# A change to a kernel

A Trainium2 kernel in Tile. Each change is traced through the code before it is run; then its result is given, and at the end why.

## The inputs

From the reference program:

~~~python
D_MODEL = 2048
BATCH = 1
SEQ = 256
DEPTH = 2
CTX_LEN = 256
GRID_W = 64
D_MIX = D_MODEL
HEAD_DIM = 128
ATTN_W = D_MIX // 2
N_HEADS = ATTN_W // HEAD_DIM
N_KV_HEADS = 2
GQA_GROUP = N_HEADS // N_KV_HEADS
KV_W = N_KV_HEADS * HEAD_DIM
POOL_W = D_MIX // 4
POOL_WINDOWS = (2, 4, 8, 16)
POOL_GROUPS = len(POOL_WINDOWS)
POOL_GC = POOL_W // POOL_GROUPS
FOURIER_W = D_MIX - ATTN_W - POOL_W
FOURIER_GROUPS = 4
FOURIER_GC = FOURIER_W // FOURIER_GROUPS
OFF_Q = 0
OFF_K = OFF_Q + ATTN_W
OFF_V = OFF_K + KV_W
OFF_POOL = OFF_V + KV_W
OFF_FOURIER = OFF_POOL + POOL_W
OFF_GATE = OFF_FOURIER + FOURIER_W
IN_W = OFF_GATE + D_MIX
Q_BLOCK = 128
ROPE_THETA = 10000.0
AXIS_ROT = HEAD_DIM // 2
EPS = 1e-6
DEPTH_2 = 1
D_MIX_2 = D_MODEL
GM_WIDTH = D_MIX_2 // 2
LRU_WIDTH = D_MIX_2 - GM_WIDTH
CHUNK = 128
GM_HEADS = 8
GM_HEAD_DIM = GM_WIDTH // GM_HEADS
LRU_HEADS = 8
LRU_BLOCK = LRU_WIDTH // LRU_HEADS
LRU_CONV = 4
LRU_C = 8.0
FFN_MULT = 3
D_FF = FFN_MULT * D_MODEL
def setup_inputs(seed=0):
    out = dict(first_inputs(seed))
    for name, value in second_inputs(seed + 1).items():
        if name != "x":
            out[name + "_2"] = value
    return out
def setup_inputs(seed=0):
    import zlib
    import numpy as np
    out = dict(_drawn_inputs(seed))
    spreads = {}
    factors = {'ctx': 3.182,
     'ada_b': 5.725,
     'norm_g': 8.0,
     'q_norm_g': 8.0,
     'k_norm_g': 8.0,
     'pool_scale': 8.0,
     'gm_v_g_2': 3.728,
     'gm_v_b_2': 21.489,
     'lru_ba_2': 24.499,
     'lru_bx_2': 8.0,
     'ffn_conv_b_2': 4.719}
    for name, (base, spread) in spreads.items():
        noise = np.random.default_rng([zlib.crc32(name.encode()), seed]).standard_normal(out[name].shape)
        drawn = base * np.exp(spread * noise) if base else spread * noise
        out[name] = __import__('jax').numpy.asarray(drawn.astype(out[name].dtype))
    for name, factor in factors.items():
        out[name] = (out[name] * factor).astype(out[name].dtype)
    return out
~~~

## The kernel

This version passes the check below. Parts that the changes do not touch are left out, as marked.

~~~python
from collections import deque
from contextlib import ExitStack, nullcontext
from functools import partial
import concourse.bass as bass
import concourse.tile as tile
from concourse import mybir
F32 = mybir.dt.float32
F32R = mybir.dt.float32r
AF = mybir.ActivationFunctionType
ALU = mybir.AluOpType
AX = mybir.AxisListType
PSUM = bass.MemoryType.PSUM
DRAM = bass.MemoryType.DRAM
P = 128
D = 2048
KT = D // P
NX = 256
NT = 512
IN_W = 4608
DFF = 6144
EPS = 1e-6
LN_EPS = 1e-5
WINDOWS = (2, 4, 8, 16)
def f(ap):
    return ap.bitcast(F32)
class Kern:
    def __init__(self, ctx, tc, a, out):
        self.tc, self.nc, self.a, self.out = tc, tc.nc, a, out
        self.pg = ctx.enter_context(tc.tile_pool(name="pg", bufs=1))
        self.ps = ctx.enter_context(tc.tile_pool(name="ps", bufs=1, space=PSUM))
        self.dr = ctx.enter_context(tc.tile_pool(name="dr", bufs=1, space=DRAM))
        self.q_slot = 0
        self.halves = {}
        self.queue, self.active = deque(), []
        self.slot, self.start_rate, self.start_acc, self.spent = 0, 0.5, 0.0, 0.0
        self.nacc = 0
        self.late = self.hot = False
    def A(self, name, dt=F32, shape=(P, 512)):
        return self.pg.tile(list(shape), dt, tag="A", bufs=48, name=name)
    def B(self, name, dt=F32, shape=(P, 512)):
        return self.pg.tile(list(shape), dt, tag="B", bufs=12, name=name)
    def C(self, name, dt=F32, shape=(P, 512)):
        return self.pg.tile(list(shape), dt, tag="C", bufs=8, name=name)
    def S(self, name, dt=F32, shape=(P, 512)):
        return self.pg.tile(list(shape), dt, tag="S", bufs=7, name=name)
    def half(self, name, i):
        if i % 2 == 0:
            self.halves[name] = self.C(name)
        return self.halves[name][:, (i % 2) * 256:(i % 2 + 1) * 256]
    def E(self, name, shape=(P, 512)):
        return self.pg.tile(list(shape), F32, tag="E", bufs=2, name=name)
    def one(self, name, shape, dt=F32, bufs=1):
        return self.pg.tile(list(shape), dt, tag=name, bufs=bufs, name=name)
    def small(self, name, shape):
        return self.pg.tile(list(shape), F32, tag="sm%d" % shape[-1], bufs=6 if shape[-1] < 64 else 2, name=name)
    BANKS = {"acc": 4, "misc": 3, "ada": 1}
    def bank(self, tag, name):
        return self.ps.tile([P, 512], F32, tag=tag, bufs=self.BANKS[tag], name=name)
    def accs(self, n, ring=None):
        if ring is None:
            ring = ["acc"] * 4 + (["ada"] if self.late else [])
        r = [self.bank(ring[(self.nacc + i) % len(ring)], "acc") for i in range(n)]
        self.nacc += n
        return r
    def misc(self, name="misc"):
        return self.bank("misc", name)
    def _issue(self, kind, src, nk, width):
        if kind == "page":
            raw = self.B("apage")
        else:
            raw = self.pg.tile([P, 1024], F32, tag="wraw", bufs=5, name="wraw")
        dst = raw[:, :width]
        if nk > 1:
            dst = dst.rearrange("p (k c) -> p k c", k=nk)
            src = src.rearrange("(k p) c -> p k c", p=P)
        self.nc.sync.dma_start(dst, src)
        return raw
    def _split(self, raw, width):
        hi = self.pg.tile([P, 1024], F32R, tag="whi", bufs=3, name="whi")
        lo = self.pg.tile([P, 1024], F32R, tag="wlo", bufs=3, name="wlo")
        with self.tc.high_priority() if self.hot else nullcontext():
            self.split(hi[:, :width], lo[:, :width], raw[:, :width])
        return hi, lo
    def execute(self, steps, ahead=3):
        plan = [r for st in steps for r in st[0]]
        ready = []
        p = nsplit = live = 0
        for reqs, fn in steps:
            n = len(reqs)
            if not n:
                fn()
                continue
            while len(ready) < min(len(plan), p + n + max(ahead, 2 * n)):
                ready.append(self._issue(*plan[len(ready)]))
            while nsplit < len(ready) and (plan[nsplit][0] != "w" or live < 3):
                if plan[nsplit][0] == "w":
                    ready[nsplit] = self._split(ready[nsplit], plan[nsplit][3])
# ... lines 98 to 104 left out
        self.flush()
    def defer(self, fn, *args):
        self.queue.append((fn, args))
    def rate(self, r):
        self.start_rate, self.start_acc = r, 0.0
    def _advance(self, item):
        try:
            item[0] = self.slot + next(item[1])
        except StopIteration:
            self.active.remove(item)
    def tick(self):
        self.slot += 1
        for item in list(self.active):
            if item[0] <= self.slot:
                self._advance(item)
        self.start_acc = min(self.start_acc + self.start_rate, 4.0)
        while self.start_acc >= 1.0 and self.queue and len(self.active) < 4:
            self.start_acc -= 1.0
            fn, args = self.queue.popleft()
            g = fn(*args)
            if g is not None:
# ... lines 126 to 128 left out
    def flush(self):
        self.until(lambda: not (self.queue or self.active))
    def until(self, cond):
        for _ in range(10000):
            if cond():
                return
            self.tick()
        raise RuntimeError("tasks that never end")
    def spend(self, us):
        self.spent += us
        while self.spent >= 1.25:
            self.spent -= 1.25
            self.tick()
    @staticmethod
    def mix_in(main, bg, first=0, per=1.0):
        out, bg, acc = [], list(bg), 0.0
        for i, st in enumerate(main):
            out.append(st)
            if i >= first:
                acc += per
                while acc >= 1.0 and bg:
                    out.append(bg.pop(0))
                    acc -= 1.0
        return out, bg
    def chunks(self, ncols, ks):
        kc = 1024 // ncols
        return [ks[i:i + kc] for i in range(0, len(ks), kc)]
    def req(self, w, c0, ncols, ch):
        return "w", w[ch[0] * P:(ch[-1] + 1) * P, c0:c0 + ncols], len(ch), len(ch) * ncols
    def mm3(self, out, lhi, llo, rhi, rlo, start, stop):
        mm = self.nc.tensor.matmul
        mm(out, lhi, rhi, start=start, stop=False)
        mm(out, lhi, rlo, start=False, stop=False)
        mm(out, llo, rhi, start=False, stop=stop)
    def proj_steps(self, w, c0, ncols, ks, body, merge):
        chs = self.chunks(ncols, ks)
        groups = [[ch] for ch in chs[:-merge]] + [chs[-merge:]]
        def step(i, chs, *ws):
            terms = [(k, kk * ncols, hi, lo) for ch, (hi, lo) in zip(chs, ws) for kk, k in enumerate(ch)]
            body(terms, i == 0, i == len(groups) - 1)
        return [([self.req(w, c0, ncols, ch) for ch in g], partial(step, i, g)) for i, g in enumerate(groups)]
    def proj_fm(self, w, c0, ncols, ks, hi, lo, n, evac, tags=None, merge=None):
        per = 512 // n
        nt = ncols // P
        banks = []
        def body(terms, first, last):
            if first:
                banks.extend(self.accs(nt // per, tags))
            for t in range(nt):
                b, i = divmod(t, per)
                dst = banks[b][:, i * n:(i + 1) * n]
                for x, (k, o, whi, wlo) in enumerate(terms):
                    cs = slice(o + t * P, o + (t + 1) * P)
                    self.mm3(dst, whi[:, cs], wlo[:, cs], hi(k), lo(k), first and x == 0 and i == 0,
                             last and x == len(terms) - 1 and i == per - 1)
                if last and i == per - 1:
                    evac(b, banks[b])
                self.spend(len(terms) * 3 * n / 2400.0)
        return self.proj_steps(w, c0, ncols, ks, body, merge or (2 if ncols == 1024 and tags is None else 1))
    def proj_tm(self, w, c0, ncols, ks, hi, lo, ntok, evac, tags=None, merge=None):
        nh = ncols // 512
        banks = []
        def body(terms, first, last):
            if first:
                banks.extend(self.accs(nh * ntok, tags))
            for h in range(nh):
                for t in range(ntok):
                    ps = banks[h * ntok + t]
                    for x, (k, o, whi, wlo) in enumerate(terms):
                        cs = slice(o + h * 512, o + (h + 1) * 512)
                        self.mm3(ps, hi(k)[:, t * P:(t + 1) * P], lo(k)[:, t * P:(t + 1) * P], whi[:, cs], wlo[:, cs],
                                 first and x == 0, last and x == len(terms) - 1)
                    if last:
                        evac(t, h, ps)
                    self.spend(len(terms) * 3 * 512 / 2400.0)
        return self.proj_steps(w, c0, ncols, ks, body, merge or (2 if ncols == 1024 and tags is None else 1))
    def split(self, hi, lo, src):
        self.nc.scalar.copy(hi, src)
        self.nc.vector.tensor_tensor(lo, src, f(hi), ALU.subtract)
    def ada_round(self, l, f0, n):
        w = self.a["ada_w"]
        kp = 512 // n
        kc = max(2, kp)
        st = {}
        def step(k0, *ws):
            nc = self.nc
            if k0 == 0:
                st["ps"] = self.bank("ada", "ada_ps")
            for kk in range(0, kc, 2):
                for j in range(4):
                    k = kk + j // 2
                    o = k % kp * n
                    nc.tensor.matmul(st["ps"][32 * j:32 * j + 32, :n], self.cstat[:, k0 + k, :],
                                     ws[k // kp * 2 + j % 2][:, o:o + n],
                                     start=k0 + kk == 0, stop=k0 + kk == KT - 2, tile_position=(0, 32 * j))
            if k0 + kc == KT:
                self.ada_sb = self.S("ada_sb")
                nc.scalar.copy(self.ada_sb[:, :n], st["ps"][:, :n])
        return [([("page", w[l, k * P:(k + kp) * P, c0:c0 + n], kp, 512)
                  for k in range(k0, k0 + kc, kp) for c0 in (f0, D + f0)], partial(step, k0)) for k0 in range(0, KT, kc)]
    def ada_finish(self, l, f0, n):
        nc = self.nc
        nb = n // P
        sb = self.ada_sb
        tp = self.misc("ada_t")
        for b in range(nb):
            nc.tensor.transpose(tp[:, b * P:(b + 1) * P], sb[:, b * P:(b + 1) * P], self.ident)
        tv = tp[:, :n].rearrange("p (b j m) -> p b j m", b=nb, m=32)
        ad = self.ad[l]
        t0 = f0 // P
        for i in range(2):
            s = slice(i * KT + t0, i * KT + t0 + nb)
            nc.vector.tensor_tensor(ad[:, s, :], tv[:, :, i, 0:2],
                                    self.adab[l][:, s].unsqueeze(2).to_broadcast([P, nb, 2]), ALU.add)
# ... lines 243 to 246 left out
    def ada_span(self, l, c0, nm):
        w = self.a["ada_w"]
        acc = []
        def step(k0, wt):
            nc = self.nc
            if k0 == 0:
                acc.append(self.E("acc0"))
                if nm == 2:
                    acc.append(self.bank("ada", "acc1"))
            for k in (k0, k0 + 1):
                x = wt[:, (k - k0) * 512:(k - k0 + 1) * 512]
                for m in range(nm):
                    cm = self.silu_c[:, m * 16 + k:m * 16 + k + 1]
                    if k == 0:
                        nc.vector.tensor_scalar(acc[m], x, cm, None, ALU.mult)
                    else:
                        nc.vector.scalar_tensor_tensor(acc[m], x, cm, acc[m], ALU.mult, ALU.add)
            if k0 == KT - 2:
                sums = []
                for m in range(nm):
                    sums.append(self.S("ada_acc"))
                    nc.scalar.copy(sums[m], acc[m])
                self.defer(self.ada_sum, l, c0, sums)
        return [([("raw", w[l, k * P:(k + 2) * P, c0:c0 + 512], 2, 1024)],
                 partial(step, k)) for k in range(0, KT, 2)]
    def ada_sum(self, l, c0, sums):
# ... lines 273 to 276 left out
        ps = self.misc("ada_ps")
# ... lines 278 to 288 left out
        t0 = c0 // P
        bias = self.adab[l][:, t0:t0 + 4].rearrange("p (j b) -> p b j", j=2)
        for m in range(nm):
            o = ad[:, t0:t0 + 4, m].rearrange("p (j b) -> p b j", j=2)
            nc.vector.tensor_tensor(o, tv[:, :, 2 * m:2 * m + 2, 0], bias, ALU.add)
        if 16 <= t0 < 32:
            ng = self.col("norm_g", l * 16 + t0 - 16, 4).unsqueeze(2).to_broadcast([P, 4, 2])
            nc.vector.scalar_tensor_tensor(self.gs[l][:, t0 - 16:t0 - 12, :], ad[:, t0:t0 + 4, :], 1.0, ng,
                                           ALU.add, ALU.mult)
    def col(self, name, i0=0, n=1):
        o = self.cmap[name] + i0
        return self.cols[:, o:o + n]
    def setup(self):
# ... lines 302 to 319 left out
        self.silu_c = th
        self.cstat = self.E("cstat", shape=(P, KT, 32))
        nc.vector.memset(self.cstat, 0.0)
        for m in range(2):
# ... lines 324 to 329 left out
    def columns(self, q, group):
        for _ in self.columns_later(q, group):
            pass
# ... lines 333 to 347 left out
    def dft_consts(self):
        nc, a = self.nc, self.a
        q = nc.gpsimd
        self.cn = self.C("cn", shape=(P, 2, 256))
        self.sn = self.C("sn", shape=(P, 2, 256))
        self.rcnt = self.one("rcnt", [P, 4, 16])
        self.ccsc = self.C("ccsc", shape=(P, 256))
        q.dma_start(self.ccsc, a["k_ccsc"])
        q.dma_start(self.rcnt, a["k_rcnt"].partition_broadcast(P))
        q.dma_start(self.cn, a["k_cn"].rearrange("(t p) m -> p t m", p=P))
        q.dma_start(self.sn, a["k_sn"].rearrange("(t p) m -> p t m", p=P))
    def setup_late(self):
# ... lines 360 to 370 left out
        for g in groups:
            self.defer(self.columns_later, q, g)
    def rope_consts(self, l):
        nc, a = self.nc, self.a
        q = nc.gpsimd
# ... lines 376 to 381 left out
        for n, sc in (("q", scale), ("k", 1.0)):
# ... lines 383 to 394 left out
            self.tab[n], self.gb[n] = t, g
    def mix_consts(self, l):
        nc, a = self.nc, self.a
        q = nc.gpsimd
# ... lines 399 to 415 left out
    def rstd_small(self, out, ss, n):
        nc = self.nc
        nc.vector.tensor_scalar(out, ss, 1.0 / n, EPS, ALU.mult, ALU.add)
        nc.gpsimd.tensor_tensor(out, out, self.nhalf[:, :out.shape[-1]], ALU.pow)
    def token_sums(self, sq, nt):
        s = self.misc("ssum")
        for t in range(nt):
            self.nc.tensor.matmul(s[:, t:t + 1], sq[:, t * P:(t + 1) * P], self.ones[:, 0:1], start=True, stop=True)
        return s[:, :nt]
    def rstd_col(self, sq, nt, n):
        s = self.token_sums(sq, nt)
        col = self.small("rs_col", (P, 4))[:, :nt]
        self.rstd_small(col, s, n)
        return col
    def rstd_tokens(self, sq, nt, n):
        return self.bcast_cols(self.rstd_col(sq, nt, n), nt)
    def bcast_cols(self, col, nt):
        nc = self.nc
        r = self.misc("rbc")
        for t in range(nt):
            b = self.small("bcw", (P, P))
            if t % 2:
                nc.scalar.activation(b, self.ident, AF.Copy, scale=col[:, t:t + 1])
            else:
                nc.vector.tensor_scalar(b, self.ident, col[:, t:t + 1], None, ALU.mult)
            nc.tensor.matmul(r[:, t * P:(t + 1) * P], self.ones, b, start=True, stop=True)
        return r
    def load_x(self):
        nc, a = self.nc, self.a
        xs = (a["x"][0], a["ctx"][0])
        ssp = self.one("ssp", [P, 4, 4])
        rs = self.one("rs0", [P, 4])
        xt = [[], [], [], []]
        for j in range(4):
            for t in range(4):
                x = self.A("xt")
                nc.sync.dma_start(x, xs[t // 2][(t % 2) * P:(t % 2 + 1) * P, j * 512:(j + 1) * 512])
                junk = self.S("junk")
                nc.scalar.activation(junk, x, AF.Square, accum_out=ssp[:, t, j:j + 1])
                xt[j].append(x)
        for k in range(KT):
            tp = self.misc("xT")
            for t in range(4):
                nc.tensor.transpose(tp[:, t * P:(t + 1) * P], xt[k // 4][t][:, k % 4 * P:(k % 4 + 1) * P], self.ident)
            self.xT.append(self.A("xT"))
            nc.vector.tensor_copy(self.xT[k], tp)
        ss = self.one("ss0", [P, 4])
        nc.vector.tensor_reduce(ss, ssp, axis=AX.X, op=ALU.add)
        self.rstd_small(rs, ss, D)
        rb = self.bcast_cols(rs, 4)
        self.rb0 = self.E("rb0")
        nc.scalar.copy(self.rb0, rb)
    def h_layer0(self, k):
        hi, lo = self.A("hhi", F32R), self.A("hlo", F32R)
        for m in range(2):
            s = slice(m * 256, (m + 1) * 256)
            self.modulate(0, k, m, self.rb0[:, s], hi[:, s], lo[:, s])
        self.h.append((hi, lo))
    def modulate(self, l, k, m, rb, hi, lo):
        nc = self.nc
        y = self.S("xn")
        sh = self.ad[l][:, k, m:m + 1]
        nc.vector.scalar_tensor_tensor(y[:, :256], self.xT[k][:, m * 256:(m + 1) * 256], self.gs[l][:, k, m:m + 1], rb,
                                       ALU.mult, ALU.mult)
        nc.scalar.activation(hi, y[:, :256], AF.Identity, bias=sh)
        nc.vector.scalar_tensor_tensor(lo, y[:, :256], sh, f(hi), ALU.add, ALU.subtract)
    def end_startup(self):
        self.hot = True
        self.in_order.__exit__(None, None, None)
    def spill_x(self, ks):
        if 0 in ks:
            self.xd = self.dr.tile([D, NT], F32, name="xd")
        dep = mybir.DependencyInfo(mybir.DependencyClass.Sync, mybir.DependencyReason.DATA)
        for k in ks:
            ins = self.nc.sync.dma_start(self.xd[k * P:(k + 1) * P, :], self.xT[k])
            self.tc.add_manual_dep(getattr(ins, "ins", ins), self.fin, dep, reason="after the startup's loads")
    def Q(self, name):
        return self.A(name) if self.l == 0 else self.B(name)
    def qk_post(self, n, t, y, nh):
        nc = self.nc
        w = nh * P
        z = self.S("qz")
        yv = y[:, :w].rearrange("p (h d) -> p h d", h=nh)
        zv = z[:, :w].rearrange("p (h d) -> p h d", h=nh)
        nc.scalar.activation(z[:, :w], y[:, :w], AF.Square)
        ss = self.small("qss", (P, 4))[:, :nh]
        nc.vector.tensor_reduce(ss, zv, axis=AX.X, op=ALU.add)
        rs = self.small("qrs", (P, 4))[:, :nh]
        self.rstd_small(rs, ss, P)
        nc.vector.tensor_tensor(yv, yv, rs.unsqueeze(2).to_broadcast([P, nh, P]), ALU.mult)
        if t >= 2:
            nc.gpsimd.tensor_tensor(yv, yv, self.gb[n].unsqueeze(1).to_broadcast([P, nh, P]), ALU.mult)
            return
        tab = self.tab[n]
        z5 = z[:, :w].rearrange("p (h x s i) -> p h x s i", h=nh, x=2, s=2)
        y5 = y[:, :w].rearrange("p (h x s i) -> p h x s i", h=nh, x=2, s=2)
        sv = tab[:, 1, t].rearrange("p (x s i) -> p x s i", x=2, s=2)
        for s in range(2):
            nc.vector.tensor_tensor(z5[:, :, :, s, :], y5[:, :, :, 1 - s, :],
                                    sv[:, :, s, :].unsqueeze(1).to_broadcast([P, nh, 2, 32]), ALU.mult)
        nc.vector.tensor_tensor(yv, yv, tab[:, 0, t].unsqueeze(1).to_broadcast([P, nh, P]), ALU.mult)
        nc.vector.tensor_tensor(y[:, :w], y[:, :w], z[:, :w], ALU.add)
    def evac_kv(self, t, ps):
        nc = self.nc
        y = self.Q("kq")
        nc.scalar.copy(y[:, 0:256], ps[:, 0:256])
        nc.scalar.copy(self.v[t // 2][:, t % 2, :], ps[:, 256:512])
        self.defer(self.k_tail, t, y)
    def k_tail(self, t, y):
        nc = self.nc
        self.qk_post("k", t, y, 2)
        yield 10
        tp = self.misc("kTp")
        for h in range(2):
            nc.tensor.transpose(tp[:, h * P:(h + 1) * P], y[:, h * P:(h + 1) * P], self.ident)
        for h in range(2):
            nc.scalar.copy(self.kT[h][:, t * P:(t + 1) * P], tp[:, h * P:(h + 1) * P])
        self.nk += 1
        self.q_slot = self.slot
    def evac_q(self, g, t, ps):
        y = self.Q("qq")
        self.nc.scalar.copy(y, ps)
        self.defer(self.q_tail, g, t, y)
    def q_tail(self, g, t, y):
        nc = self.nc
        self.qk_post("q", t, y, 4)
        yield 10
        tp = self.misc("qTp")
        for h in range(4):
            nc.tensor.transpose(tp[:, h * P:(h + 1) * P], y[:, h * P:(h + 1) * P], self.ident)
        qT = self.B("qT")
        nc.scalar.copy(qT, tp)
        self.qT[g, t] = qT
    def attention(self, g, t, h):
        nc = self.nc
        while (g, t) not in self.qT or self.nk < 4 or self.slot < self.q_slot + 2:
            yield 1
        k0, nk = (0, 512) if t < 2 else (256, 256)
        sc = self.misc("sc")
        nc.tensor.matmul(sc[:, :nk], self.qT[g, t][:, h * P:(h + 1) * P], self.kT[g][:, k0:k0 + nk], start=True, stop=True)
        mx = self.small("mx", (P, 1))
        nc.vector.tensor_reduce(mx, sc[:, :nk], axis=AX.X, op=ALU.max, negate=True)
# ... lines 558 to 560 left out
        rc = self.small("rc", (P, 1))
        nc.vector.reciprocal(rc, sm)
        nc.vector.tensor_scalar(p[:, :nk], p[:, :nk], rc, None, ALU.mult)
        yield 3
        tp = self.misc("pTp")
        for c in range(nk // P):
            nc.tensor.transpose(tp[:, c * P:(c + 1) * P], p[:, c * P:(c + 1) * P], self.ident)
        pT = self.S("pT")
        nc.scalar.copy(pT[:, :nk], tp[:, :nk])
        yield 2
        o = self.misc("pv")
        for c in range(nk // P):
            nc.tensor.matmul(o[:, :P], self.v[(k0 // P + c) // 2][:, c % 2, g * P:(g + 1) * P], pT[:, c * P:(c + 1) * P],
                             start=c == 0, stop=c == nk // P - 1)
        nc.vector.tensor_copy(self.mixed(g * 4 + h)[:, t * P:(t + 1) * P], o[:, :P])
    def pool_branch(self, gi, src, n):
        nc = self.nc
        us = []
        for s in range(n // 256):
            u = self.Q("pu")
            nc.gpsimd.memset(u[:, 0:8], 0.0)
            nc.gpsimd.memset(u[:, 264:272], 0.0)
            nc.scalar.copy(u[:, 8:264], src[:, s * 256:(s + 1) * 256])
            us.append(u)
        self.defer(self.pool_tail, gi, us, n)
    def pool_tail(self, gi, us, n):
        nc = self.nc
        win = WINDOWS[gi]
        res = self.S("pooled")
        for s, u in enumerate(us):
            cur, half = u, 1
            lo, hi = 0, 272
            while half < win:
                nw = self.S("pw_")
                a, b = (1, 0) if half == 1 else (half // 2, half // 2)
                lo, hi = lo + a, hi - b
                nc.gpsimd.tensor_tensor(nw[:, lo:hi], cur[:, lo - a:hi - a], cur[:, lo + b:hi + b], ALU.add)
                cur = nw
                half *= 2
            r = res[:, s * 256:(s + 1) * 256]
            nc.vector.scalar_tensor_tensor(r, cur[:, 8:264], 1.0 / win, u[:, 8:264], ALU.mult, ALU.subtract)
            for e, t in ((0, 0), (8, 248)):
                nc.vector.tensor_tensor(r[:, t:t + 8], cur[:, 8 + t:16 + t], self.rcnt[:, gi, e:e + 8], ALU.mult)
                nc.vector.tensor_tensor(r[:, t:t + 8], r[:, t:t + 8], u[:, 8 + t:16 + t], ALU.subtract)
        yield 10
        y = self.misc("poolmm")
        nc.tensor.matmul(y[:, :n], self.pw[:, gi, :], res[:, :n], start=True, stop=True)
        nc.scalar.activation(self.mixed(8 + gi)[:, :n], y[:, :n], AF.Copy, scale=self.col("pool_scale", self.l * 4 + gi))
    def fourier_branch(self, gi, src, n):
        u = self.mixed(12 + gi)
        self.nc.scalar.copy(u[:, :n], src)
        self.defer(self.fourier_tail, gi, u, n)
    def fourier_tail(self, gi, u, n):
        nc = self.nc
        yield 2
        for i in range(n // 256):
            zp = self.misc("fz")
            for t in range(2):
                nc.tensor.matmul(zp[:, t * 256:(t + 1) * 256], u[:, (i * 2 + t) * P:(i * 2 + t + 1) * P],
                                 self.ab[gi // 2][:, gi % 2, :], start=True, stop=True)
            z = self.S("fzs", shape=(P, 2, 256))
            nc.vector.tensor_copy(z.rearrange("p a b -> p (a b)"), zp)
            yield 3
            y = self.misc("fy")
            for t in range(2):
                nc.tensor.matmul(y[:, :256], z[:, t, 0:P], self.cn[:, t, :], start=t == 0, stop=False)
                nc.tensor.matmul(y[:, :256], z[:, t, P:2 * P], self.sn[:, t, :], start=False, stop=t == 1)
            nc.scalar.copy(self.mixed(12 + gi)[:, i * 256:(i + 1) * 256], y[:, :256])
    def gate(self, j, src, n):
        nc = self.nc
        t = self.S("th")
        nc.scalar.activation(t[:, :n], src, AF.Tanh, scale=0.5)
        nc.vector.scalar_tensor_tensor(t[:, :n], t[:, :n], 1.0, src, ALU.add, ALU.mult)
        m = self.mixed(j)[:, :n]
        nc.vector.scalar_tensor_tensor(m, t[:, :n], 0.5, m, ALU.mult, ALU.mult)
    def layer0(self):
        nc, a = self.nc, self.a
        w_in, w_out = a["w_in"][0], a["w_out"][0]
        self.nh = 0
        self.h, self.mix, self.qT, self.pr = [], [None] * KT, {}, {}
        def mixed(j):
            if self.mix[j] is None:
                self.mix[j] = self.A("mix")
            return self.mix[j]
        self.mixed = mixed
        hi = lambda k: self.h[k][0]
        lo = lambda k: self.h[k][1]
        ks = list(range(KT))
        fm = lambda c0, n, evac, **kw: self.proj_fm(w_in, c0, n, ks, hi, lo, NT, evac, **kw)
        pool = lambda b: (lambda t, ps: self.pool_branch(b + t, ps, NT))
        kvc, pc = self.chunks(512, ks), self.chunks(256, ks)
        kv = self.proj_tm(w_in, 1024, 512, ks, hi, lo, 4, lambda t, h, ps: self.evac_kv(t, ps))
        p01 = fm(1536, 256, pool(0), tags=["misc", "misc"])
        steps = []
        side, done = [], 0
        for size in [256] * 7 + [128] * 2:
            m, left = self.mix_in(self.ada_round(0, done * P, size), side[:-1], per=0.8)
            steps += m + left + side[-1:] + [([], partial(self.ada_finish, 0, done * P, size))]
            if done == 4:
                steps.append(([], partial(self.rope_consts, 0)))
            new = done + size // P
            steps += [([], partial(self.h_layer0, k)) for k in range(done, new)]
            side = [st for st, ch in list(zip(p01, pc)) + list(zip(kv, kvc)) if done <= ch[-1] < new]
            done = new
            if done == 12:
                steps.append(([], self.kv_alloc))
        ada = []
        for l, first, last in ((0, 4096, 6144), (1, 0, 4096)):
            for c0 in range(first, last, 512):
                ada += self.ada_span(l, c0, 2)
        for c0 in range(4096, 5120, 512):
            ada += self.ada_span(1, c0, 1)
        later = lambda fn, *args: ([], partial(self.defer, fn, *args))
        flush = [([], self.flush)]
        main = [([], partial(self.spill_x, range(16))), ([], self.end_startup), later(self.mix_consts, 0)] + side
        for g in range(2):
            main += self.proj_tm(w_in, g * 512, 512, ks, hi, lo, 4, lambda t, h, ps, g=g: self.evac_q(g, t, ps))
            main += [later(self.attention, g, t, h) for t in range(4) for h in range(4)]
        main.append(([], self.setup_late))
        main += fm(2048, 512, lambda t, ps: self.fourier_branch(t, ps, NT))
        main += fm(2048 - 256, 256, pool(2))
        order = list(range(8, 16)) + list(range(8))
        def prod(j):
            ph, pl = self.A("phi", F32R), self.A("plo", F32R)
            self.split(ph, pl, self.mix[j])
            self.pr[j] = (ph, pl)
        prods = [([], partial(prod, j)) for j in order]
        for g in (2, 3, 0, 1):
            if g == 0:
                main += flush
            gate = fm(2560 + g * 512, 512, lambda t, ps, g=g: self.gate(g * 4 + t, ps, NT))
            if g == 1:
                gate, _ = self.mix_in(gate, prods[:12], per=2.0)
            main += gate
        main += prods[12:]
        def reload(g):
            for k in range(g * 4, g * 4 + 4):
                self.xT[k] = self.A("xT")
                nc.gpsimd.dma_start(self.xT[k], self.xd[k * P:(k + 1) * P, :])
        def resid(k, ps, ms):
            xT = self.xT[k]
            for i, m in enumerate(ms):
                s = slice(m * 256, (m + 1) * 256)
                nc.vector.scalar_tensor_tensor(xT[:, s], ps[:, i * 256:(i + 1) * 256], self.ad[0][:, 32 + k, m:m + 1],
                                               xT[:, s], ALU.mult, ALU.add)
            if k == 0:
                self.sqa = self.E("sqa")
            s = slice(ms[0] * 256, (ms[-1] + 1) * 256)
            self.sum_sq(self.sqa[:, s], xT[:, s], k == 0)
        def evac(g, b, ps):
            resid(g * 4 + b, ps, (0, 1))
        def evac_half(m, b, ps):
            for j in range(2):
                resid(12 + b * 2 + j, ps[:, j * 256:(j + 1) * 256], (m,))
        for g in range(3):
            main.append(([], partial(reload, g)))
            main += self.proj_fm(w_out, g * 512, 512, order, lambda k: self.pr[k][0], lambda k: self.pr[k][1], NT,
                                 partial(evac, g))
            if g == 1:
                main += [([], partial(self.rope_consts, 1)), later(self.mix_consts, 1)]
        main.append(([], partial(reload, 3)))
        for m in (1, 0):
            s = slice(m * 256, (m + 1) * 256)
            main += self.proj_fm(w_out, 1536, 512, order, lambda k, s=s: self.pr[k][0][:, s],
                                 lambda k, s=s: self.pr[k][1][:, s], NX, partial(evac_half, m))
            main.append(later(self.h_layer1, m))
        n_proj = sum(1 for st in main if st[0]) - 12
        out, acc, done = [], 0.0, 0
        for st in main:
            out.append(st)
            if st[0]:
                acc += len(ada) / n_proj
                while done < len(ada) and done < acc:
                    out.append(ada[done])
                    done += 1
        return steps + out + ada[done:]
    def kv_alloc(self):
        self.kT = [self.B("kT") for _ in range(2)]
        self.v = [self.B("v", shape=(P, 2, 256)) for _ in range(2)]
        self.nk = 0
    def sum_sq(self, acc, x, first):
        nc = self.nc
        if first:
            nc.scalar.activation(acc, x, AF.Square)
            return
        n = x.shape[-1]
        sq = self.S("sqt")
        nc.scalar.activation(sq[:, :n], x, AF.Square)
        nc.gpsimd.tensor_tensor(acc, acc, sq[:, :n], ALU.add)
    def h_layer1(self, m):
        nc = self.nc
        s = slice(m * 256, (m + 1) * 256)
        yield 3
        col = self.rstd_col(self.sqa[:, s], 2, D)
        yield 2
        rb = self.bcast_cols(col, 2)
        for k in range(KT):
            self.modulate(1, k, m, rb[:, :256], self.pr[k][0][:, s], self.pr[k][1][:, s])
            if k % 2:
                yield 1
        self.nh += 1
    def begin_layer1(self):
        self.l = 1
        self.late = True
        self.qT = {}
        self.kv_alloc()
        self.mixed = lambda j: self.xT[j][:, 256:512]
        self.h = self.pr
    def layer1(self):
        nc, a = self.nc, self.a
        w_in, w_out = a["w_in"][1], a["w_out"][1]
        ks = list(range(KT))
        hi = lambda k: self.h[k][0][:, 0:256]
        lo = lambda k: self.h[k][1][:, 0:256]
        later = lambda fn, *args: ([], partial(self.defer, fn, *args))
        steps = [([], self.begin_layer1)]
        for m in (1, 0):
            sl = slice(m * 256, (m + 1) * 256)
            steps.append(([], lambda m=m: self.until(lambda: self.nh >= 2 - m)))
            steps += self.proj_tm(w_in, 1024, 512, ks, lambda k, s=sl: self.h[k][0][:, s], lambda k, s=sl: self.h[k][1][:, s],
                                  2, lambda t, h, ps, m=m: self.evac_kv(m * 2 + t, ps))
        main = []
        for g in range(2):
            main += self.proj_tm(w_in, g * 512, 512, ks, hi, lo, 2, lambda t, h, ps, g=g: self.evac_q(g, t, ps))
            main += [later(self.attention, g, t, h) for t in range(2) for h in range(4)]
        def evac_pf(b, ps):
            for j in range(2):
                i = b * 2 + j
                if i < 4:
                    self.pool_branch(i, ps[:, j * 256:(j + 1) * 256], NX)
                else:
                    self.fourier_branch(i - 4, ps[:, j * 256:(j + 1) * 256], NX)
        def evac_g(g, b, ps):
            for j in range(2):
                i = g * 8 + b * 2 + j
                self.gate(i, ps[:, j * 256:(j + 1) * 256], NX)
                self.split(self.h[i][0][:, 256:512], self.h[i][1][:, 256:512], self.mixed(i))
        main += self.proj_fm(w_in, 1536, 1024, ks, hi, lo, NX, evac_pf)
        for g in (1, 0):
            if g == 0:
                main.append(([], self.flush))
            main += self.proj_fm(w_in, 2560 + g * 1024, 1024, ks, hi, lo, NX, partial(evac_g, g))
        ada = []
        for c0 in range(5120, 6144, 512):
            ada += self.ada_span(1, c0, 1)
        main, ada = self.mix_in(main, ada, first=20, per=0.6)
        steps += main + ada
        order = list(range(8, 16)) + list(range(8))
        def evac(g, b, ps):
            for j in range(2):
                k = g * 8 + b * 2 + j
                x = self.xT[k][:, 0:256]
                nc.vector.scalar_tensor_tensor(x, ps[:, j * 256:(j + 1) * 256], self.ad[1][:, 32 + k, 0:1], x,
                                               ALU.mult, ALU.add)
                self.after_layer1(k)
        def begin_out():
            sq = self.E("sq1")
            self.sqx, self.sqy = sq[:, 0:256], sq[:, 256:512]
        steps += [([], begin_out), later(self.block2_consts)]
        for g in range(2):
            steps += self.proj_fm(w_out, g * 1024, 1024, order, lambda k: self.h[k][0][:, 256:512],
                                  lambda k: self.h[k][1][:, 256:512], NX, partial(evac, g))
        return steps
    def after_layer1(self, k):
        nc = self.nc
        x = self.xT[k][:, 0:256]
        fg = self.col("final_norm_g", k)
        nc.vector.tensor_scalar(self.xT[k][:, 256:512], x, fg, None, ALU.mult)
        self.sum_sq(self.sqx, x, k == 0)
        self.sum_sq(self.sqy, self.xT[k][:, 256:512], k == 0)
        h = self.S("h2")
        nc.vector.tensor_scalar(h[:, :256], self.xT[k][:, 256:512], self.col("norm1_g", k), None, ALU.mult)
        hi, lo = self.h[k]
        self.split(hi[:, 0:256], lo[:, 0:256], h[:, :256])
# ... lines 835 to 858 left out
    def block2_consts(self):
# ... lines 860 to 862 left out
        T = lambda n: self.one("spl_" + n, [P, 8])
# ... lines 864 to 912 left out
    def block2(self):
        nc, a = self.nc, self.a
        w_in, w_out = a["w_in_2"][0], a["w_out_2"][0]
        ks = list(range(KT))
        hi = lambda k: self.h[k][0][:, 0:256]
        lo = lambda k: self.h[k][1][:, 0:256]
        self.xr, self.yl, self.ym = [None] * 8, [None] * 8, [None] * 8
        self.vt, self.yh, self.h3 = {}, {}, []
        later = lambda fn, *args: ([], partial(self.defer, fn, *args))
        def begin():
            sqp = self.E("sqp")
            self.sqm, self.sql = sqp[:, 0:256], sqp[:, 256:512]
        steps = [([], self.flush), later(self.block2_rstd), later(begin), ([], partial(self.rate, 0.8))]
# ... lines 926 to 934 left out
        def begin_out():
            self.sq2 = self.E("sq2")[:, 0:256]
            self.x2d = self.dr.tile([NX, D], F32, name="x2d")
        steps.append(([], begin_out))
        def evac(g, b, ps):
            for j in range(2):
                self.resid2(g * 8 + b * 2 + j, ps[:, j * 256:(j + 1) * 256])
# ... lines 942 to 944 left out
        def end():
            yield 8
            rb = self.rstd_tokens(self.sq2, 2, D)
            self.r3b = self.E("r3b", shape=(P, 256))
            nc.vector.tensor_copy(self.r3b, rb[:, :256])
        steps.append(later(end))
        return steps
    def scaled(self, name, ps, r):
        x = self.S(name)
        self.nc.vector.tensor_tensor(x.rearrange("p (j t) -> p j t", j=2), ps.rearrange("p (j t) -> p j t", j=2),
                                     r.unsqueeze(1).to_broadcast([P, 2, 256]), ALU.mult)
        return x
    def lru_front(self, b, ps):
        x = self.scaled("xl", ps, self.r12b)
        for j in range(2):
            self.defer(self.lru_conv, b * 2 + j, x[:, j * 256:(j + 1) * 256])
    def lru_conv(self, i, x):
        nc = self.nc
        y = self.half("xr", i)
        cw = lambda w: self.col("lru_conv_w", w * 8 + i)
        nc.scalar.activation(y, x, AF.Identity, scale=cw(3), bias=self.col("lru_conv_b", i))
        for d in (1, 2, 3):
            nc.vector.scalar_tensor_tensor(y[:, d:], x[:, :256 - d], cw(3 - d), y[:, d:], ALU.mult, ALU.add)
        self.xr[i] = y
# ... lines 969 to 990 left out
    def lru_scan(self, i):
        nc = self.nc
        th, a, b = self.xT[i][:, 0:256], self.xT[8 + i][:, 0:256], self.xr[i]
        nc.scalar.activation(th, th, AF.Sqrt, scale=-1.0)
        nc.gpsimd.tensor_tensor(b, b, th, ALU.mult)
        nc.vector.tensor_tensor_scan(th, a, b, 0.0, ALU.mult, ALU.add)
    def lru_out(self, b, ps):
        g = self.scaled("gl", ps, self.r12b)
        self.nc.scalar.activation(g, g, AF.Gelu_apprx_tanh)
        for j in range(2):
            self.defer(self.lru_gate, b * 2 + j, g[:, j * 256:(j + 1) * 256])
    def lru_gate(self, i, g):
        nc = self.nc
        y = self.xT[i][:, 0:256]
        nc.vector.tensor_tensor(y, y, g, ALU.mult)
        self.yl[i] = y
        self.sum_sq(self.sql, y, i == 0)
    def evac_v(self, t, h, ps):
        nc = self.nc
        v = self.C("vt")
        nc.scalar.activation(v, ps, AF.Gelu_apprx_tanh, scale=self.r12[:, t:t + 1])
        self.vt[t, h] = v
    def layernorm_v(self, t):
        nc = self.nc
        st = self.small("bst", (P, 12))
# ... lines 1016 to 1027 left out
    def gm_out(self, b, ps):
        u = self.scaled("gu", ps, self.r12b)
        self.nc.scalar.activation(u, u, AF.Gelu_apprx_tanh)
        for j in range(2):
            self.gm_mix(b * 2 + j, u[:, j * 256:(j + 1) * 256])
# ... lines 1033 to 1068 left out
        hi, lo = t3[:, 0:256], t3[:, 256:512]
# ... lines 1070 to 1073 left out
    def spill_x2(self, j):
        nc = self.nc
        yield 3
        for t in range(2):
            tp = self.misc("x2t")
            for b in range(4):
                nc.tensor.transpose(tp[:, b * P:(b + 1) * P], self.xT[j * 4 + b][:, t * P:(t + 1) * P], self.ident)
            s = self.S("x2s")
            nc.scalar.copy(s, tp)
            nc.gpsimd.dma_start(self.x2d[t * P:(t + 1) * P, j * 512:(j + 1) * 512], s)
    def ffn_conv(self, i, ps):
        nc = self.nc
        xy = self.S("fxy")
        x, y = xy[:, 0:256], xy[:, 256:512]
        nc.vector.tensor_tensor(x, ps, self.r3b, ALU.mult)
        cw = lambda w: self.col("ffn_conv_w%d" % w, i)
        nc.scalar.activation(y, x, AF.Identity, scale=cw(2), bias=self.col("ffn_conv_b", i))
        for d in (1, 2):
            nc.vector.scalar_tensor_tensor(y[:, d:], x[:, :256 - d], cw(2 - d), y[:, d:], ALU.mult, ALU.add)
        return y
# ... lines 1094 to 1096 left out
        ks = list(range(KT))
        hi = lambda k: self.h3[k][0]
        lo = lambda k: self.h3[k][1]
# ... lines 1100 to 1102 left out
        def gate_tail(g, i, ps):
            y = self.ffn_conv(g * 8 + i, ps)
            ge[i] = self.half("ge", i)
            nc.scalar.activation(ge[i], y, AF.Gelu_apprx_tanh)
        def val_tail(g, i, ps):
            y = self.ffn_conv(48 + g * 8 + i, ps)
            nc.vector.tensor_tensor(y, y, ge[i], ALU.mult)
            t = self.A("act", F32R)
            self.split(t[:, 0:256], t[:, 256:512], y)
            act[g * 8 + i] = (t[:, 0:256], t[:, 256:512])
        def evac_gate(g, b, ps):
            for j in range(2):
                self.defer(gate_tail, g, b * 2 + j, ps[:, j * 256:(j + 1) * 256])
        def evac_val(g, b, ps):
            for j in range(2):
                self.defer(val_tail, g, b * 2 + j, ps[:, j * 256:(j + 1) * 256])
        steps = [([], partial(self.rate, 0.3))]
# ... lines 1120 to 1123 left out
        def begin_down():
            self.ssf = self.one("ssf", [P, 2, 4])
            for j in range(4):
                t = self.C("fg")
                nc.scalar.dma_start(t, a["final_g_2"][j * 512:(j + 1) * 512].partition_broadcast(P))
                fg.append(t)
            for t in range(2):
                for j in range(4):
                    r = self.B("x2r")
                    nc.gpsimd.dma_start(r, self.x2d[t * P:(t + 1) * P, j * 512:(j + 1) * 512])
                    res[t, j] = r
        steps.append(([], begin_down))
        def evac(j0, t, h, ps):
            j = j0 + h
            r = res[t, j]
            nc.vector.tensor_tensor(r, ps, r, ALU.add)
            junk = self.S("junk2")
            nc.scalar.activation(junk, r, AF.Square, accum_out=self.ssf[:, t, j:j + 1])
            (nc.vector if j == 3 else nc.gpsimd).tensor_tensor(r, r, fg[j], ALU.mult)
# ... lines 1143 to 1161 left out
    def run(self):
        self.l = 0
        self.xT = []
        E = mybir.EngineType
        self.in_order = self.tc.manual_schedule(engines={E.DVE, E.Pool})
        self.in_order.__enter__()
        self.setup()
        self.load_x()
        self.execute(self.layer0() + self.layer1() + self.block2() + self.ffn())
def build(tc, a, out):
    with ExitStack() as ctx:
        Kern(ctx, tc, a, out).run()
# ... lines 1174 to 1192 left out
        lo = np.clip(t - w // 2, 0, NX - 1)
        hi = np.clip(t + (w - w // 2) - 1, 0, NX - 1)
# ... lines 1195 to 1197 left out
_INS = ["x", "c", "ctx", "c_ctx", "ada_w", "ada_b", "norm_g", "w_in", "q_norm_g", "k_norm_g", "pool_w", "pool_scale",
# ... lines 1199 to 1202 left out
def kernel(**inputs):
# ... lines 1204 to 1210 left out
    for n, v in given.items():
        arrays[f"in_{n}_dram"] = v
        aps[n] = nc.dram_tensor(f"in_{n}_dram", v.shape, mybir.dt.from_np(v.dtype), kind="ExternalInput").ap()
    out = nc.dram_tensor("out_0_dram", (1, NX, D), F32, kind="ExternalOutput").ap()
# ... lines 1215 to 1219 left out
~~~

## The check

Each version is built for the chip and then run in the instruction-level simulator with its race detector on. The run must end, and the outputs must be finite and agree with the reference within bounds. A version can fail by a data race, a semaphore race, a deadlock, NaN or inf, wrong values, a read of memory that it has not written, or a refusal by the build. The simulator fills memory that was never written with NaN and refuses most reads of bytes that still belong to an earlier tile. Tile gives a tile its slot at its first write; tiles of one tag take their slots in the order in which the code first writes them, while other ready work may be reordered; a deadlock over slots is found when the kernel is built. The race detector takes semaphore waits and drains, with what follows from them, as order. Queue order serves between TensorE's matmuls and transposes, except in the row-tile case below; on another engine it does not order a compute instruction's write after an earlier compute instruction's read, whatever the distance. It also counts as data races, when nothing orders them, two engines on one PSUM bank and 32-partition quadrant, reads included; two matmuls from different row tiles of one tiling mode into one bank and quadrant; and two Pool instructions in which different Q7 cores both read or both write the same 16 partitions, the cores being counted from each operand's start partition. A wait on an engine's compute instruction covers its earlier compute instructions. Most reads of SBUF or PSUM bytes last written under another tensor's name are refused, padding included.

## Change 1, to the kernel above

~~~diff
--- before.py
+++ after.py
@@ -457,7 +457,7 @@
             tp = self.misc("xT")
             for t in range(4):
                 nc.tensor.transpose(tp[:, t * P:(t + 1) * P], xt[k // 4][t][:, k % 4 * P:(k % 4 + 1) * P], self.ident)
-            self.xT.append(self.A("xT"))
+            self.xT.append(self.A("xT") if k < 14 else self.C("xT"))
             nc.vector.tensor_copy(self.xT[k], tp)
         ss = self.one("ss0", [P, 4])
         nc.vector.tensor_reduce(ss, ssp, axis=AX.X, op=ALU.add)
@@ -515,6 +515,30 @@
                                     sv[:, :, s, :].unsqueeze(1).to_broadcast([P, nh, 2, 32]), ALU.mult)
         nc.vector.tensor_tensor(yv, yv, tab[:, 0, t].unsqueeze(1).to_broadcast([P, nh, P]), ALU.mult)
         nc.vector.tensor_tensor(y[:, :w], y[:, :w], z[:, :w], ALU.add)
+    def part_page(self, name, key, i, ps):
+        if i == 0:
+            self.parts[name, key] = self.mixed(12 + key) if name == "f" else self.Q(name)
+            self.nc.scalar.copy(self.parts[name, key], ps)
+        else:
+            y = self.parts[name, key]
+            self.nc.vector.tensor_tensor(y, ps, y, ALU.add)
+        return self.parts[name, key]
+    def part_kv(self, i, t, ps):
+        if i < 3:
+            self.part_page("kq", t, i, ps)
+            return
+        y = self.parts["kq", t]
+        self.nc.vector.tensor_tensor(y[:, 0:256], ps[:, 0:256], y[:, 0:256], ALU.add)
+        self.nc.vector.tensor_tensor(self.v[t // 2][:, t % 2, :], ps[:, 256:512], y[:, 256:512], ALU.add)
+        self.defer(self.k_tail, t, y)
+    def part_q(self, i, g, t, ps):
+        y = self.part_page("qq", (g, t), i, ps)
+        if i == 3:
+            self.defer(self.q_tail, g, t, y)
+    def part_fourier(self, i, gi, ps):
+        u = self.part_page("f", gi, i, ps)
+        if i == 3:
+            self.defer(self.fourier_tail, gi, u, NT)
     def evac_kv(self, t, ps):
         nc = self.nc
         y = self.Q("kq")
@@ -637,7 +661,7 @@
         nc, a = self.nc, self.a
         w_in, w_out = a["w_in"][0], a["w_out"][0]
         self.nh = 0
-        self.h, self.mix, self.qT, self.pr = [], [None] * KT, {}, {}
+        self.h, self.mix, self.qT, self.pr, self.parts = [], [None] * KT, {}, {}, {}
         def mixed(j):
             if self.mix[j] is None:
                 self.mix[j] = self.A("mix")
@@ -648,22 +672,30 @@
         ks = list(range(KT))
         fm = lambda c0, n, evac, **kw: self.proj_fm(w_in, c0, n, ks, hi, lo, NT, evac, **kw)
         pool = lambda b: (lambda t, ps: self.pool_branch(b + t, ps, NT))
-        kvc, pc = self.chunks(512, ks), self.chunks(256, ks)
-        kv = self.proj_tm(w_in, 1024, 512, ks, hi, lo, 4, lambda t, h, ps: self.evac_kv(t, ps))
         p01 = fm(1536, 256, pool(0), tags=["misc", "misc"])
-        steps = []
-        side, done = [], 0
-        for size in [256] * 7 + [128] * 2:
-            m, left = self.mix_in(self.ada_round(0, done * P, size), side[:-1], per=0.8)
-            steps += m + left + side[-1:] + [([], partial(self.ada_finish, 0, done * P, size))]
-            if done == 4:
-                steps.append(([], partial(self.rope_consts, 0)))
-            new = done + size // P
-            steps += [([], partial(self.h_layer0, k)) for k in range(done, new)]
-            side = [st for st, ch in list(zip(p01, pc)) + list(zip(kv, kvc)) if done <= ch[-1] < new]
-            done = new
-            if done == 12:
-                steps.append(([], self.kv_alloc))
+        def ada_chunk(f0, n, extra=()):
+            t0, nb = f0 // P, n // P
+            return (self.ada_round(0, f0, n) + [([], partial(self.ada_finish, 0, f0, n))]
+                    + [([], partial(self.h_layer0, k)) for k in range(t0, t0 + nb)] + list(extra))
+        def part(i):
+            ks = list(range(4 * i, 4 * i + 4))
+            st = self.proj_tm(w_in, 1024, 512, ks, hi, lo, 4, lambda t, h, ps: self.part_kv(i, t, ps))
+            st.insert(1, p01[i])
+            for g in range(2):
+                st += self.proj_tm(w_in, g * 512, 512, ks, hi, lo, 4, lambda t, h, ps, g=g: self.part_q(i, g, t, ps))
+            return st + self.proj_fm(w_in, 2048, 512, ks, hi, lo, NT, partial(self.part_fourier, i))
+        parts = [part(i) for i in range(4)]
+        steps = ada_chunk(0, 256)
+        m, left = self.mix_in(ada_chunk(256, 256), parts[0][:1], first=4, per=1.0)
+        steps += m + left + [([], partial(self.rope_consts, 0))]
+        bg = [ada_chunk(512, 256) + ada_chunk(768, 256),
+              [([], partial(self.spill_x, range(8)))] + ada_chunk(1024, 256) + ada_chunk(1280, 256),
+              [([], partial(self.spill_x, range(8, 12)))] + ada_chunk(1536, 256) + ada_chunk(1792, 128)
+              + ada_chunk(1920, 128)]
+        for i in range(3):
+            m, left = self.mix_in(parts[i][1 if i == 0 else 0:], bg[i], per=len(bg[i]) / (8.0 if i == 0 else 9.0))
+            steps += m + left
+        steps += [([], self.kv_alloc), ([], partial(self.spill_x, range(12, 16))), ([], self.end_startup)]
         ada = []
         for l, first, last in ((0, 4096, 6144), (1, 0, 4096)):
             for c0 in range(first, last, 512):
@@ -672,12 +704,9 @@
             ada += self.ada_span(1, c0, 1)
         later = lambda fn, *args: ([], partial(self.defer, fn, *args))
         flush = [([], self.flush)]
-        main = [([], partial(self.spill_x, range(16))), ([], self.end_startup), later(self.mix_consts, 0)] + side
-        for g in range(2):
-            main += self.proj_tm(w_in, g * 512, 512, ks, hi, lo, 4, lambda t, h, ps, g=g: self.evac_q(g, t, ps))
-            main += [later(self.attention, g, t, h) for t in range(4) for h in range(4)]
+        main = [later(self.mix_consts, 0)] + parts[3]
+        main += [later(self.attention, g, t, h) for g in range(2) for t in range(4) for h in range(4)]
         main.append(([], self.setup_late))
-        main += fm(2048, 512, lambda t, ps: self.fourier_branch(t, ps, NT))
         main += fm(2048 - 256, 256, pool(2))
         order = list(range(8, 16)) + list(range(8))
         def prod(j):
~~~

### Trace

1. The diff in order.
 - `load_x`: `xT[14]` and `xT[15]` move from tag A (48 slots) to tag C (8).
 - `part_page`, `part_kv`, `part_q`, `part_fourier`: new running sums in SBUF. The pages are `Q("kq")`, `Q("qq")` and `mixed(12 + key)`; the sources are acc banks.
 - `layer0`: `self.parts` is added. The kv, q and fourier projections are cut into four parts of four k-tiles. `p01[i]` is inserted second in part `i`. Startup chunks are mixed between the parts, and `spill_x` is split into three calls.
 - `main`: it starts with `mix_consts` and `parts[3]`. The attention tasks follow, and the old fourier projection goes.

2. Operands of the sums. At i=0 `nc.scalar.copy(self.parts[name, key], ps)` writes a whole 512-column page. Later `tensor_tensor(y, ps, y, ALU.add)` has one PSUM input and one SBUF input on VectorE. The Trainium skill's PSUM page allows at most one PSUM tensor input, so this is legal. The page was written by the i=0 copy, since parts run 0, 1, 2, 3. This place closes.

3. Chunk arithmetic. `chunks(512, ks)` with four k-tiles gives kc=2, hence two steps. `chunks(256, 16 tiles)` gives kc=4, hence four p01 steps, one per part. A part has 2+1+4+2 = 9 steps, which agrees with the divisor 9.0, and 8 remain for part 0 after its first step. `first` and `last` in `proj_steps` are local to a part, so start and stop close each group. The first kv step reads h 0 and 1, made by `ada_chunk(0, 256)`; `p01[0]` reads h 0 to 3, made before it. Indices close.

4. PSUM occupancy. `p01` takes two of three misc banks at `p01[0]` and holds them until its `last` step, `p01[3]`. `ada_finish` takes one misc bank at a time. Startup fits with the third bank.

5. Tag C. `xT[14]` and `xT[15]` are read by `h_layer0` and by `spill_x(range(12, 16))`, then released; `reload` writes new A tiles. Which other C tiles are live is partly in left-out lines (`rope_consts`, `mix_consts`, `setup`), so no sum can be formed.

6. Tag A through startup. `load_x` writes 16 `xt` and 14 `xT`; the `xt` free after the transposes.
 - During part 0: 14 xT + 8 (h 0 to 3) + 4 kq + 8 qq + 4 f = 38, and h 4 to 7 bring 46.
 - During part 1: spilling 0 to 7 frees 8, and h 8 to 11 take 8, so 46.
 - During part 2: spilling 8 to 11 frees 4, giving 42; h 12 and 13 give 46; h 14 gives 48.
 - h 15 asks for two more while `xT[12]` and `xT[13]` are live.

7. Does h 15 stall for ever? The spill of 12 and 13 is later in the code, but it is a sync DMA. It reads finished `xT` tiles, and only DVE and Pool are held in order by `manual_schedule`. Its other dependency is `self.fin`, whose assignment is not printed. If `fin` comes no later than the last `ada_finish`, the spill can run ahead and free the two slots. This is tight but not a proven cycle.

8. State at the start of part 3, all xT spilled. A holds 32 h tiles, 4 kq, 8 qq and 4 f pages: 48 of 48. The h tiles stay until the gate projections. The f pages are `mix[12..15]` and stay until the products. Only kq and qq can go early, through `k_tail` and `q_tail`.

9. First A request after that. Part 3 is kv step 0, `p01[3]`, kv step 1, and so on. `p01[3]` has `last` true, so its evac runs `pool_branch(0)` and `pool_branch(1)`. Each does `u = self.Q("pu")` twice, and `self.l` is 0, so four A tiles are first written by `nc.gpsimd.memset(u[:, 0:8], 0.0)`. No slot is free. Can a kq or qq page be freed before that memset?

10. Release of kq. `part_kv` with i=3 adds into `y` and defers `k_tail`, which alone ends the page's use: `qk_post`, then the transposes. This allocates no A tile, and the third misc bank can serve `kTp` while the pool banks are stuck, so neither of those blocks it. What remains is `z = self.S("qz")`, first written by `nc.scalar.activation(z[:, :w], y[:, :w], AF.Square)`.

11. Order on tag S. `pool_branch` defers `pool_tail` during `p01[3]`; `part_kv` defers `k_tail` during kv step 1, later. `tick` takes from the left of the queue. `pool_tail` runs its first section, with no yield before it, through `nw = self.S("pw_")` and `res`. So in the code the `pw_` and `pooled` tiles are written before any `qz`. Tiles of one tag are first written in code order, so `qz` waits for the first `pw_`, an add that reads `u`.

12. Closing the loop: `pu` waits for an A slot; the slot waits for `k_tail` to finish with a kq page; `k_tail` waits for `qz`; `qz` waits for `pw_`; `pw_` reads `pu`. Reordering of ready work does not help, since no member becomes ready.

13. Other ways out. `q_tail` uses the same `qz` in S and is deferred later still. Releasing h needs every gate projection; the gates' evacuations write `th` in S after `pw_`, and `main` reaches them after a second pool projection that needs further `pu` tiles. The f pages are read by `gate` and `prod`, later again. Before the change `evac_kv` and `evac_q` made pages only at the end of each projection; here 16 pages are held when the pool pages are asked for.

14. Remaining places. The shift of `nacc` alters only which ring bank comes next. `attention` guards itself with `self.nk < 4` and the `qT` lookup, and `kv_alloc` runs before part 3, so `nk` and `v` exist. Neither gives an earlier failure.

15. Weighing. The stall at h 15 is possible but has an exit. The stall at `pu` in part 3 rests on printed counts, 32 + 16 = 48 plus 4, and on the queue order, and has no exit on any schedule. The forecast is a deadlock over A slots, found when the kernel is built.

Verdict before the run: it deadlocks (chance of passing: 7 in 100).

### Result

The version deadlocked.

~~~text
DeadlockException: Deadlock detected!
Tile gb_q_6082 (needed by I-6083, InstDMACopy from kernel.py::384) is waiting for a slot of tag 'gb_q' (without tag= or offset=, a tile's tag is its name) of pool 'pg' (bufs=1); all of that tag's slots are held by gb_q_533.
Tile gb_k_6091 (needed by I-6092, InstDMACopy from kernel.py::384) is waiting for a slot of tag 'gb_k' (without tag= or offset=, a tile's tag is its name) of pool 'pg' (bufs=1); all of that tag's slots are held by gb_k_542.
Tile pu_2149 (needed by I-2150, InstMemset from kernel.py::605) is waiting for a slot of tag 'A' of pool 'pg' (bufs=48); all of that tag's slots are held by hhi_1004, hhi_1014, hhi_1274, hhi_1284, hhi_1505, hhi_1515, hhi_1770, hhi_1780, hhi_1918, hhi_2058, hhi_377, hhi_387, hhi_510, hhi_520, hhi_765, hhi_775, hlo_1005, hlo_1015, hlo_1275, hlo_1285, hlo_1506, hlo_1516, hlo_1771, hlo_1781, hlo_1919, hlo_2059, hlo_378, hlo_388, hlo_511, hlo_521, hlo_766, hlo_776, kq_605, kq_613, kq_621, kq_629, mix_970, mix_978, mix_986, mix_994, qq_731, qq_739, qq_747, qq_755, qq_844, qq_852, qq_860, qq_868.
Tile acc1_2506 (needed by I-2508, InstTensorScalarPtr from kernel.py::261) is waiting for a slot of tag 'ada' of pool 'ps' (bufs=1); all of that tag's slots are held by acc1_2120.
Tile wraw_2578 (needed by I-2579, InstDMACopy from kernel.py::76) is waiting for a slot of tag 'wraw' (without tag= or offset=, a tile's tag is its name) of pool 'pg' (bufs=5); all of that tag's slots are held by wraw_2368, wraw_2445, wraw_2503, wraw_2521, wraw_2572.
If the tiles on a line above must be live at the same time, raise bufs= for their tag or give some of them another tag.
  line 1244, in kernel: with tile.TileContext(nc) as tc:
~~~

## Trying a fix

Steps 8 to 12 found it: `pu_2149`, memset by I-2150, waits on tag A, whose 48 holders are 32 h, 4 `kq`, 8 `qq` and 4 `mix` tiles. is repaired here by a patch that queues `k_tail` before `pool_tail`, then stops attention's backlog starving pools 2 and 3.

~~~diff
--- before.py
+++ after.py
@@ -681,8 +681,10 @@
             ks = list(range(4 * i, 4 * i + 4))
             st = self.proj_tm(w_in, 1024, 512, ks, hi, lo, 4, lambda t, h, ps: self.part_kv(i, t, ps))
-            st.insert(1, p01[i])
+            if i < 3:
+                st.insert(1, p01[i])
             for g in range(2):
                 st += self.proj_tm(w_in, g * 512, 512, ks, hi, lo, 4, lambda t, h, ps, g=g: self.part_q(i, g, t, ps))
-            return st + self.proj_fm(w_in, 2048, 512, ks, hi, lo, NT, partial(self.part_fourier, i))
+            st += self.proj_fm(w_in, 2048, 512, ks, hi, lo, NT, partial(self.part_fourier, i))
+            return st + (p01[3:] if i == 3 else [])
         parts = [part(i) for i in range(4)]
         steps = ada_chunk(0, 256)
@@ -706,7 +708,7 @@
         flush = [([], self.flush)]
         main = [later(self.mix_consts, 0)] + parts[3]
-        main += [later(self.attention, g, t, h) for g in range(2) for t in range(4) for h in range(4)]
+        main += fm(2048 - 256, 256, pool(2))
         main.append(([], self.setup_late))
-        main += fm(2048 - 256, 256, pool(2))
+        att = [later(self.attention, g, t, h) for g in range(2) for t in range(4) for h in range(4)]
         order = list(range(8, 16)) + list(range(8))
         def prod(j):
@@ -719,4 +721,6 @@
                 main += flush
             gate = fm(2560 + g * 512, 512, lambda t, ps, g=g: self.gate(g * 4 + t, ps, NT))
+            if g >= 2:
+                gate, att = self.mix_in(gate, att, per=2.0)
             if g == 1:
                 gate, _ = self.mix_in(gate, prods[:12], per=2.0)
~~~

With `p01[3]` last, `k_tail` and `q_tail` precede `pool_tail` and free 12 A slots for eight `pu` tiles. Pools 2 and 3 now finish before their gate reads them; afterwards 32 h plus 16 `mix` tiles fill A exactly. Sixteen gate steps take two attentions each, limiting waiting `ada_acc` tiles in S. Left-out task lengths, `setup_late` and tags C and S remain the risk; passing is likelier than not. Chance of passing: 68 in 100.

The patched version passed the check.

The pass confirms the first fault's cure for the check; the patched version was not run on a chip. Ending part 3 with `p01[3]` lets the tails free their pages. That pools 2 and 3 would starve, and "now finish before their gate reads them", leans on left-out lines; no run tested those hunks alone. Attention gives up its place straight after part 3 and is queued among gates 2 and 3.

## Why change 1 failed

The rule is the check's: tiles of one tag are first written in code order. A page's release must therefore come, on every tag it uses, before the writes that wait for that page.

Before change 1, the 4 `pu` pages of `p01` were asked for beside 32 h tiles and the 16 `xT` tiles that the spill just before frees. The 4 `kq` pages came after them in the code: 40 slots once the `xT` tiles are gone. The q pages came later still.

On a chip. The build stops while the instructions are being ordered, so no program exists and nothing reaches a chip.

The trace in hindsight. The forecast was right. Steps 8, 9, 11 and 12 decided it, and the count of step 8 matches the message's holders.

A link in step 10 is false: it says the third misc bank can serve `kTp`, "so neither of those blocks it". `poolmm` also uses misc, its task starts earlier, and both tasks `yield 10`. `poolmm` is therefore written before `kTp` in the code and reads `res`, which needs `pu`, so misc order holds `k_tail` too. The verdict stands through S.

The result settles step 7: all 32 h tiles hold slots, h 15 among them, so the spill did free its tiles. Steps 5, 7 and 11 lean on left-out lines: the constants, `fin` and part of `tick`; the misc order above leans on `tick` too. The patched version passed with the sums and their pages kept.

To carry over. When partial sums keep pages of a shared tag alive, count the tag's holders at its next new tile. If the tag is full, check that some releasing task precedes, in code order on every tag they share, the tasks waiting on that tile.
